# Dense feed-forward down projection rewritten to produce feature-major output in PSUM, with its evacuation, transposes and semaphore counts removed or renumbered

A Trainium2 kernel in raw Bass, reviewed for correctness before it was run.

## The reference

~~~python
import math
import jax, jax.numpy as jnp
from jax import lax
import numpy as np
D_MODEL = 1024
BATCH = 1
SEQ = 256
DEPTH = 2
CONF_WIDTH = 512
CONF_KERNEL = 31
SSM_D_INNER = 1024
SSM_HEADDIM = 64
SSM_HEADS = SSM_D_INNER // SSM_HEADDIM
SSM_GROUPS = 2
SSM_STATE = 128
SSM_CONV = 4
SSM_CHUNK = 128
SSM_XBC = SSM_D_INNER + 2 * SSM_GROUPS * SSM_STATE
ATTN_HEADS = 8
ATTN_HEAD_DIM = 64
ATTN_WIDTH = ATTN_HEADS * ATTN_HEAD_DIM
MOBA_BLOCK = 256
MOBA_TOPK = 3
MOBA_Q_CHUNK = 64
FFN_DENSE = 2816
N_EXPERTS = 8
MOE_TOPK = 2
FFN_EXPERT = 3584
N_BRANCHES = 3
EPS = 1e-6
IN_SPLITS = (2 * CONF_WIDTH, SSM_D_INNER, SSM_XBC, SSM_HEADS, 3 * ATTN_WIDTH, N_BRANCHES * D_MODEL)
IN_WIDTH = 2 * CONF_WIDTH + SSM_D_INNER + SSM_XBC + SSM_HEADS + 3 * ATTN_WIDTH + N_BRANCHES * D_MODEL
kernel_name = 'hybrid_conformer_ssd_moba_moe_block'
def _split(a, sizes):
    idx = np.cumsum(np.array(sizes))[:-1].tolist()
    return jnp.split(a, idx, axis=-1)
def _rmsnorm(x, w):
    xf = x.astype(jnp.float32)
    y = xf * lax.rsqrt(jnp.mean(xf * xf, axis=-1, keepdims=True) + EPS)
    return (y * w.astype(jnp.float32)).astype(x.dtype)
def _layernorm(x, w, b):
    xf = x.astype(jnp.float32)
    mu = jnp.mean(xf, axis=-1, keepdims=True)
    xc = xf - mu
    y = xc * lax.rsqrt(jnp.mean(xc * xc, axis=-1, keepdims=True) + EPS)
    return (y * w.astype(jnp.float32) + b.astype(jnp.float32)).astype(x.dtype)
def _causal_dwconv(x, w, b):
    k = w.shape[0]
    y = lax.conv_general_dilated(
        x, w[:, None, :].astype(x.dtype), window_strides=(1,), padding=((k - 1, 0),),
        dimension_numbers=('NWC', 'WIO', 'NWC'), feature_group_count=x.shape[-1])
    return y + b
def _swiglu(h, wg, wu, wd):
    return (jax.nn.silu(h @ wg) * (h @ wu)) @ wd
def _ssd(x, dt, a, bm, cm, d_skip):
    bsz, s, h, p = x.shape
    g, n = bm.shape[2], bm.shape[3]
    r = h // g
    lc = SSM_CHUNK
    nc = s // lc
    xr = x.reshape(bsz, nc, lc, g, r, p)
    dtr = dt.reshape(bsz, nc, lc, g, r)
    br = bm.reshape(bsz, nc, lc, g, n)
    cr = cm.reshape(bsz, nc, lc, g, n)
    ad = (dtr * a.reshape(g, r)).astype(jnp.float32).transpose(0, 3, 4, 1, 2)
    a_cum = jnp.cumsum(ad, axis=-1)
    xdt = xr * dtr[..., None]
    causal = jnp.tril(jnp.ones((lc, lc), dtype=bool))
    seg = a_cum[..., :, None] - a_cum[..., None, :]
    lmat = jnp.where(causal, jnp.exp(jnp.where(causal, seg, 0.0)), 0.0)
    cb = jnp.einsum('bclgn,bcsgn->bgcls', cr, br)
    y_diag = jnp.einsum('bgrcls,bcsgrp->bclgrp', cb[:, :, None] * lmat, xdt)
    decay_states = jnp.exp(a_cum[..., -1:] - a_cum)
    states = jnp.einsum('bcsgn,bgrcs,bcsgrp->bcgrpn', br, decay_states, xdt)
    chunk_decay = jnp.exp(a_cum[..., -1])
    def step(hstate, inp):
        s_c, d_c = inp
        return hstate * d_c[..., None, None] + s_c, hstate
    h0 = jnp.zeros((bsz, g, r, p, n), dtype=states.dtype)
    _, prev = lax.scan(step, h0, (jnp.moveaxis(states, 1, 0), jnp.moveaxis(chunk_decay, -1, 0)))
    y_off = jnp.einsum('bclgn,cbgrpn,bgrcl->bclgrp', cr, prev, jnp.exp(a_cum))
    y = y_diag + y_off + xr * d_skip.reshape(g, r)[:, :, None]
    return y.reshape(bsz, s, h * p)
def _gated_group_rmsnorm(y, z, w):
    gz = (y * jax.nn.silu(z)).astype(jnp.float32)
    shp = gz.shape
    gg = gz.reshape(shp[:-1] + (SSM_GROUPS, shp[-1] // SSM_GROUPS))
    gg = gg * lax.rsqrt(jnp.mean(gg * gg, axis=-1, keepdims=True) + EPS)
    return (gg.reshape(shp) * w.astype(jnp.float32)).astype(y.dtype)
def _moba(q, k, v):
    bsz, s, h, dh = q.shape
    nb = -(-s // MOBA_BLOCK)
    pad = nb * MOBA_BLOCK - s
    k_eff = min(MOBA_TOPK, nb)
    scale = ATTN_HEAD_DIM ** -0.5
    qt = q.transpose(0, 2, 1, 3)
    kt = jnp.pad(k.transpose(0, 2, 1, 3), ((0, 0), (0, 0), (0, pad), (0, 0)))
    vt = jnp.pad(v.transpose(0, 2, 1, 3), ((0, 0), (0, 0), (0, pad), (0, 0)))
    kb = kt.reshape(bsz, h, nb, MOBA_BLOCK, dh)
    vb = vt.reshape(bsz, h, nb, MOBA_BLOCK, dh)
    kmean = jnp.mean(kb.astype(jnp.float32), axis=3)
    bi = jnp.arange(bsz)[:, None, None, None]
    hi = jnp.arange(h)[None, :, None, None]
    def chunk(i):
        q0 = i * MOBA_Q_CHUNK
        blk = q0 // MOBA_BLOCK
        qc = lax.dynamic_slice_in_dim(qt, q0, MOBA_Q_CHUNK, axis=2)
        qpos = q0 + jnp.arange(MOBA_Q_CHUNK)
        gate = jnp.einsum('bhqd,bhnd->bhqn', qc.astype(jnp.float32), kmean)
        gate = jnp.where(jnp.arange(nb) < blk, gate, -jnp.inf)
        _, top_i = lax.top_k(gate, k_eff)
        valid = jnp.arange(k_eff) < blk
        kg = kb[bi, hi, top_i]
        vg = vb[bi, hi, top_i]
        s_sel = jnp.einsum('bhqd,bhqjkd->bhqjk', qc, kg).astype(jnp.float32) * scale
        s_sel = jnp.where(valid[:, None], s_sel, -jnp.inf)
        s_sel = s_sel.reshape(bsz, h, MOBA_Q_CHUNK, k_eff * MOBA_BLOCK)
        k_own = lax.dynamic_slice_in_dim(kt, blk * MOBA_BLOCK, MOBA_BLOCK, axis=2)
        v_own = lax.dynamic_slice_in_dim(vt, blk * MOBA_BLOCK, MOBA_BLOCK, axis=2)
        kpos = blk * MOBA_BLOCK + jnp.arange(MOBA_BLOCK)
        s_own = jnp.einsum('bhqd,bhkd->bhqk', qc, k_own).astype(jnp.float32) * scale
        s_own = jnp.where(kpos[None, :] <= qpos[:, None], s_own, -jnp.inf)
        prob = jax.nn.softmax(jnp.concatenate([s_sel, s_own], axis=-1), axis=-1).astype(v.dtype)
        p_sel = prob[..., :k_eff * MOBA_BLOCK].reshape(bsz, h, MOBA_Q_CHUNK, k_eff, MOBA_BLOCK)
        p_own = prob[..., k_eff * MOBA_BLOCK:]
        return (jnp.einsum('bhqjk,bhqjkd->bhqd', p_sel, vg)
                + jnp.einsum('bhqk,bhkd->bhqd', p_own, v_own))
    out = lax.map(chunk, jnp.arange(s // MOBA_Q_CHUNK))
    return out.transpose(1, 0, 3, 2, 4).reshape(bsz, s, h * dh)
def _token_mixer(h, w_in, conf_conv_w, conf_conv_b, conf_ln_w, conf_ln_b, conf_out,
                 ssm_conv_w, ssm_conv_b, ssm_dt_bias, ssm_A_log, ssm_D, ssm_norm_w, ssm_out,
                 attn_out, mix_out):
    bsz, s, _ = h.shape
    proj = h @ w_in
    conf_in, z, xbc, dt_raw, qkv, gate_in = _split(proj, IN_SPLITS)
    val, glu_gate = jnp.split(conf_in, 2, axis=-1)
    u = _causal_dwconv(val * jax.nn.sigmoid(glu_gate), conf_conv_w, conf_conv_b)
    u = jax.nn.silu(_layernorm(u, conf_ln_w, conf_ln_b))
    out_a = u @ conf_out
    xbc = jax.nn.silu(_causal_dwconv(xbc, ssm_conv_w, ssm_conv_b))
    xs, bm, cm = _split(xbc, (SSM_D_INNER, SSM_GROUPS * SSM_STATE, SSM_GROUPS * SSM_STATE))
    dt = jax.nn.softplus((dt_raw + ssm_dt_bias).astype(jnp.float32))
    a = -jnp.exp(ssm_A_log.astype(jnp.float32))
    y = _ssd(xs.reshape(bsz, s, SSM_HEADS, SSM_HEADDIM), dt, a,
             bm.reshape(bsz, s, SSM_GROUPS, SSM_STATE), cm.reshape(bsz, s, SSM_GROUPS, SSM_STATE), ssm_D)
    out_b = _gated_group_rmsnorm(y.astype(h.dtype), z, ssm_norm_w) @ ssm_out
    q, k, v = [t.reshape(bsz, s, ATTN_HEADS, ATTN_HEAD_DIM) for t in jnp.split(qkv, 3, axis=-1)]
    out_c = _moba(q, k, v).astype(h.dtype) @ attn_out
    g_a, g_b, g_c = jnp.split(jax.nn.sigmoid(gate_in), 3, axis=-1)
    return (g_a * out_a + g_b * out_b + g_c * out_c) @ mix_out
def _moe(h, router_w, router_b, wg, wu, wd):
    logits = (h @ router_w + router_b).astype(jnp.float32)
    top_v, top_i = lax.top_k(logits, MOE_TOPK)
    top_w = jax.nn.softmax(top_v, axis=-1)
    gates = jnp.sum(top_w[..., None] * jax.nn.one_hot(top_i, N_EXPERTS, dtype=jnp.float32), axis=-2)
    gates = gates.astype(h.dtype)
    out = jnp.zeros_like(h)
    for e in range(N_EXPERTS):
        out = out + gates[..., e:e + 1] * _swiglu(h, wg[e], wu[e], wd[e])
    return out
def setup_inputs(seed: int = 0) -> dict:
    key = jax.random.key(seed)
    ks = jax.random.split(key, 40)
    f32 = jnp.float32
    L = DEPTH
    n_dense = (DEPTH + 1) // 2
    n_moe = DEPTH // 2
    def nrm(k, shape, scale):
        return jax.random.normal(k, shape, f32) * scale
    dt0 = jnp.exp(jax.random.uniform(ks[14], (L, SSM_HEADS), f32, math.log(1e-3), math.log(1e-1)))
    return {
        'x': nrm(ks[0], (BATCH, SEQ, D_MODEL), 1.0),
        'c': nrm(ks[1], (BATCH, D_MODEL), 1.0),
        'norm1_w': 1.0 + nrm(ks[2], (L, D_MODEL), 0.02),
        'norm2_w': 1.0 + nrm(ks[3], (L, D_MODEL), 0.02),
        'ada_w': nrm(ks[4], (L, D_MODEL, 6 * D_MODEL), D_MODEL ** -0.5),
        'ada_b': nrm(ks[5], (L, 6 * D_MODEL), 0.01),
        'w_in': nrm(ks[6], (L, D_MODEL, IN_WIDTH), D_MODEL ** -0.5),
        'conf_conv_w': nrm(ks[7], (L, CONF_KERNEL, CONF_WIDTH), CONF_KERNEL ** -0.5),
        'conf_conv_b': nrm(ks[8], (L, CONF_WIDTH), 0.01),
        'conf_ln_w': 1.0 + nrm(ks[9], (L, CONF_WIDTH), 0.02),
        'conf_ln_b': nrm(ks[10], (L, CONF_WIDTH), 0.01),
        'conf_out': nrm(ks[11], (L, CONF_WIDTH, D_MODEL), CONF_WIDTH ** -0.5),
        'ssm_conv_w': nrm(ks[12], (L, SSM_CONV, SSM_XBC), SSM_CONV ** -0.5),
        'ssm_conv_b': nrm(ks[13], (L, SSM_XBC), 0.01),
        'ssm_dt_bias': dt0 + jnp.log(-jnp.expm1(-dt0)),
        'ssm_A_log': jnp.log(jax.random.uniform(ks[15], (L, SSM_HEADS), f32, 1.0, 16.0)),
        'ssm_D': 1.0 + nrm(ks[16], (L, SSM_HEADS), 0.02),
        'ssm_norm_w': 1.0 + nrm(ks[17], (L, SSM_D_INNER), 0.02),
        'ssm_out': nrm(ks[18], (L, SSM_D_INNER, D_MODEL), SSM_D_INNER ** -0.5),
        'attn_out': nrm(ks[19], (L, ATTN_WIDTH, D_MODEL), ATTN_WIDTH ** -0.5),
        'mix_out': nrm(ks[20], (L, D_MODEL, D_MODEL), D_MODEL ** -0.5),
        'ffn_w_gate': nrm(ks[21], (n_dense, D_MODEL, FFN_DENSE), D_MODEL ** -0.5),
        'ffn_w_up': nrm(ks[22], (n_dense, D_MODEL, FFN_DENSE), D_MODEL ** -0.5),
        'ffn_w_down': nrm(ks[23], (n_dense, FFN_DENSE, D_MODEL), FFN_DENSE ** -0.5),
        'moe_router_w': nrm(ks[24], (n_moe, D_MODEL, N_EXPERTS), D_MODEL ** -0.5),
        'moe_router_b': nrm(ks[25], (n_moe, N_EXPERTS), 0.01),
        'moe_w_gate': nrm(ks[26], (n_moe, N_EXPERTS, D_MODEL, FFN_EXPERT), D_MODEL ** -0.5),
        'moe_w_up': nrm(ks[27], (n_moe, N_EXPERTS, D_MODEL, FFN_EXPERT), D_MODEL ** -0.5),
        'moe_w_down': nrm(ks[28], (n_moe, N_EXPERTS, FFN_EXPERT, D_MODEL), FFN_EXPERT ** -0.5),
        'final_norm_w': 1.0 + nrm(ks[29], (D_MODEL,), 0.02),
    }
def reference(x, c, norm1_w, norm2_w, ada_w, ada_b, w_in, conf_conv_w, conf_conv_b, conf_ln_w,
              conf_ln_b, conf_out, ssm_conv_w, ssm_conv_b, ssm_dt_bias, ssm_A_log, ssm_D, ssm_norm_w,
              ssm_out, attn_out, mix_out, ffn_w_gate, ffn_w_up, ffn_w_down, moe_router_w, moe_router_b,
              moe_w_gate, moe_w_up, moe_w_down, final_norm_w):
    c_act = jax.nn.silu(c)
    for l in range(DEPTH):
        mod = c_act @ ada_w[l] + ada_b[l]
        sh1, sc1, g1, sh2, sc2, g2 = [m[:, None, :] for m in jnp.split(mod, 6, axis=-1)]
        h = _rmsnorm(x, norm1_w[l]) * (1.0 + sc1) + sh1
        mix = _token_mixer(h, w_in[l], conf_conv_w[l], conf_conv_b[l], conf_ln_w[l], conf_ln_b[l],
                           conf_out[l], ssm_conv_w[l], ssm_conv_b[l], ssm_dt_bias[l], ssm_A_log[l],
                           ssm_D[l], ssm_norm_w[l], ssm_out[l], attn_out[l], mix_out[l])
        x = x + g1 * mix
        h = _rmsnorm(x, norm2_w[l]) * (1.0 + sc2) + sh2
        if l % 2 == 0:
            j = l // 2
            f = _swiglu(h, ffn_w_gate[j], ffn_w_up[j], ffn_w_down[j])
        else:
            j = l // 2
            f = _moe(h, moe_router_w[j], moe_router_b[j], moe_w_gate[j], moe_w_up[j], moe_w_down[j])
        x = x + g2 * f
    return _rmsnorm(x, final_norm_w)
_drawn_inputs = setup_inputs
def setup_inputs(seed=0):
    import zlib
    import numpy as np
    out = dict(_drawn_inputs(seed))
    spreads = {}
    factors = {'conf_conv_b': 8.0,
     'conf_ln_b': 8.0,
     'ssm_conv_b': 13.065,
     'ssm_D': 16.803,
     'final_norm_w': 8.587,
     'conf_ln_w': 2.794,
     'ssm_norm_w': 2.67}
    for name, (base, spread) in spreads.items():
        noise = np.random.default_rng([zlib.crc32(name.encode()), seed]).standard_normal(out[name].shape)
        drawn = base * np.exp(spread * noise) if base else spread * noise
        out[name] = __import__('jax').numpy.asarray(drawn.astype(out[name].dtype))
    for name, factor in factors.items():
        out[name] = (out[name] * factor).astype(out[name].dtype)
    return out
~~~

## The kernel before

This version passed the check below.

Parts that the change does not touch are left out, as marked.

~~~python
import concourse.bass as bass
from concourse import mybir
from contextlib import ExitStack
P = 128
D_MODEL, SEQ, DEPTH = 1024, 256, 2
KT = D_MODEL // P
TT = SEQ // P
CONF_WIDTH, CONF_TAPS = 512, 31
CT = CONF_WIDTH // P
HEADS_S, GROUPS = 16, 2
DI = 1024
XT = 12
SSM_TAPS = 4
HEADS_A, DH = 8, 64
IN_WIDTH = 8208
DT_COL = 3584
FFN_DENSE, FFN_EXPERT, EXPERTS = 2816, 3584, 8
EPS = 1e-6
NEG = -1e30
PADC = CONF_TAPS - 1
VAL, GLU, Z, XBC, Q, K, V, GATE = 0, 4, 8, 16, 28, 32, 36, 40
W_CHUNKS = 32
LOOPED = 12
ADA_CHUNKS = 24
ADA_FIRST = 8
SLOTS = 6
ADA_SLOTS = 2
ADA_EARLY = 13
ADA_PAUSE = 17
ADA_BANK = (3, 6)
HALF, QUARTER = 64, 32
SIZES = (QUARTER, HALF, 96, 128, 160, 256)
GD, GE = FFN_DENSE // 256, FFN_EXPERT // 512
UNITS = 6 * GE
EXP_SLOTS = 14
R_N1, R_N2, R_ADA, R_CB, R_LW, R_LB, R_SB, R_SN, R_FN = 0, 8, 16, 64, 68, 72, 76, 88, 96
ROWS = 104
ADA_ORDER = (4, 5, 6, 7, 0, 1, 2, 3)
COLUMNS = (("pcol", DEPTH * ROWS), ("cwcol", DEPTH * CONF_TAPS * CT), ("swcol", DEPTH * SSM_TAPS * XT),
# ... lines 40 to 69 left out
def trunk(nc, x_cols, c_cols, par_cols, final_rows, ada_units, dense_units, moe_units, out):
    fp32, i32 = mybir.dt.float32, mybir.dt.int32
    ALU, ACT, AX = mybir.AluOpType, mybir.ActivationFunctionType, mybir.AxisListType
    ds = bass.ds
    ORDER, PLAN, LAST, FILLS = ring_plan()
    UNIT, AT = expert_units()
    ctx = ExitStack()
    with ctx:
        def sb(name, shape, dt=fp32):
            return ctx.enter_context(nc.sbuf_tensor(name, shape, dt))
        def sem(name):
            return ctx.enter_context(nc.semaphore(name))
# ... lines 82 to 123 left out
        ps = ctx.enter_context(nc.psum_tensor("ps", [P, 8, 512], fp32))
# ... lines 125 to 185 left out
        OTHERS = EXPERTS - 1
# ... lines 187 to 319 left out
        CV0 = 1
        HM0 = 2
        DN0 = 2
        CF0 = 2
        def released(key):
            kind, l, a = key
            if kind == "w":
                return proj_s, W_CHUNKS * l + a + 1
            if kind == "conf":
                return om_s, 16 * l + 2 * a + 2
            if kind == "attn":
                return om_s, 16 * l + 4 + 2 * a + 2
            if kind == "ssm":
                return om_s, 16 * l + 8 + a + 1
            if kind == "mix":
                return om_s, 16 * l + 12 + a + 1
            if kind in "gu":
                return gu_s, 2 * a + 2
            return dn_s, DN0 + a + 1
        def slot_of(key):
            s, n, _ = PLAN[key]
            return s, 16 * n
        def wide(s):
            return ring[:, s, :].rearrange("p (k n) -> p k n", k=8)
        def half(s):
            return ring[:, s, :].rearrange("p (k n) -> p k n", k=4)
        def rows2(s):
            return ring[:, s, :].rearrange("p (j n) -> p j n", j=2)
        def cols4(u):
            return eslot[u % EXP_SLOTS].rearrange("p (k n) -> p k n", k=4)
        def rows1(u):
            return eslot[u % EXP_SLOTS].rearrange("p (j n) -> p j n", j=2)
        def y_bank(tile, t0, rows, c):
            if rows == P:
                return ps[:, 2 + 2 * tile + c, :], slice(512 * c, 512 * (c + 1))
            width, bank = 8 * rows, 4 if tile else 2 + t0 // HALF
            return ps[rows * c:rows * (c + 1), bank, 0:width], slice(width * c, width * (c + 1))
        def token_blocks(n):
# ... lines 358 to 447 left out
        def _(sp):
            for i, a in enumerate(ADA_ORDER):
                sp.dma_start(ada_first[i], ada_units[a]).then_inc(afirst[i], 16)
                if i == 1:
                    sp.dma_start(xT[:, :, :], x_cols.rearrange("p (k n) -> p k n", k=KT)).then_inc(x_in_s, 16)
            for i, key in enumerate(ORDER):
                slot, _, before = PLAN[key]
                if before is not None:
                    sp.wait_ge(*released(before))
                sp.dma_start(ring[:, slot, :], dense_units[i]).then_inc(full[slot], 16)
            def expert_load(expert, u):
                sp.dma_start(eslot[u % EXP_SLOTS], moe_units[ds(expert, 1), u].rearrange("e p n -> p (e n)")
                             ).then_inc(efull[u % EXP_SLOTS], 16)
            for u in range(EXP_SLOTS):
                if u < ADA_SLOTS:
                    sp.wait_ge(apool_s, DEPTH * ADA_CHUNKS - ADA_FIRST)
                elif 3 <= u < 3 + SLOTS:
                    sp.wait_ge(*released(LAST[u - 3]))
# ... lines 466 to 498 left out
        def _(pool):
            g = nc.gpsimd
            g.memset(ident[:, :], 0.0).then_inc(pcst, 1)
            pool.wait_ge(pcst, 1)
            g.affine_select(out=ident[:, :], in_=ident[:, :], compare_op=ALU.not_equal, fill=1.0, base=0,
# ... lines 504 to 517 left out
            def ada_load(n):
                i = n - ADA_FIRST
                slot = (n + 1) % ADA_SLOTS
                if i < ADA_SLOTS:
                    pool.wait_ge(adam_s, ADA_FIRST)
                else:
                    pool.wait_ge(apool_s, i - ADA_SLOTS + 1)
                g.dma_start(aring[:, slot, :], ada_units[n]).then_inc(afull[slot], 16)
            steps = 0
            for n in range(ADA_FIRST, ADA_FIRST + ADA_SLOTS):
                ada_load(n)
            pool.wait_ge(ccol_s, 2)
            for n in range(ADA_FIRST, DEPTH * ADA_CHUNKS):
# ... lines 531 to 535 left out
                if n == ADA_PAUSE:
                    pool.wait_ge(ao_s, 4)
                pool.wait_ge(afull[slot], 16 * ((n - ADA_FIRST) // ADA_SLOTS + 1))
                w = aring[:, slot, :].rearrange("p (k n) -> p k n", k=KT)
                last = g.tensor_tensor(w, w, ccol[:, :].unsqueeze(2).broadcast_to([P, KT, 256]), ALU.mult)
# ... lines 541 to 549 left out
        CONSTS = 7
        @block.tensor
        def _(pe):
# ... lines 553 to 585 left out
            def norm_sums(ni):
# ... lines 587 to 591 left out
                last.then_inc(st_s, 1)
            def ada_transpose(l, q):
                n = (ADA_CHUNKS * l + 2 * q - ADA_FIRST) // 2
                pe.wait_ge(apool_s, 2 * n + 2)
                if l == 0 and n:
                    pe.wait_ge(ared_s, n)
                elif l:
                    pe.wait_ge(ared_s, n - 1)
                for j in range(4):
                    last = nc.tensor.transpose(ps[:, ada_bank(l, q), j * P:(j + 1) * P],
                                               aacc(l, 2 * q + j // 2)[:, (j % 2) * P:(j % 2 + 1) * P], ident[:, :])
                last.then_inc(atr_s, 1)
            def w_chunk(l, n, s, fill, first=False):
                pe.wait_ge(full[s], fill)
                for j in range(2):
# ... lines 607 to 630 left out
            def scores(l, h):
# ... lines 632 to 635 left out
                mm(ps[:, 3 + h % 2, 0:P], q[:, 0:P], k[:, 0:P], start=True, stop=True)
                mm(ps[:, 3 + h % 2, P:P + SEQ], q[:, P:SEQ], k[:, :], start=True, stop=True).then_inc(sc_s, 1)
            def probs_transpose(l, h):
                pe.wait_ge(pr_s, HEADS_A * l + h + 1)
# ... lines 640 to 643 left out
            def pv(l, h):
# ... lines 645 to 650 left out
                mm(ps[p0:p0 + DH, 7, c0 + P:c0 + SEQ], v_tm[:, 1, h * DH:(h + 1) * DH], pT[:, h % 2, SEQ:384],
                   start=False, stop=True).then_inc(pv_s, 1)
            def acum_bcast(l, k):
                hb, cc = k // 2, k % 2
# ... lines 655 to 675 left out
            def out_pair(l, idx, s, view, kk, cols, rhs):
# ... lines 677 to 679 left out
                for j in range(2):
                    for k in range(kk):
                        if idx == 12 and j == 0 and k % 2 == 0:
                            pe.wait_ge(mg_s, 16 * l + 9 + k // 2)
                        last = mm(ps[:, idx % 2, j * SEQ:(j + 1) * SEQ], view(s)[:, k, (cols + j) * P:(cols + j + 1) * P],
                                  rhs[:, k, :], start=(k == 0), stop=(k == kk - 1))
                last.then_inc(om_s, 1)
            def first_gates(g_slot):
                for k in range(KT):
                    pe.wait_ge(h_s, KT + k + 1)
                    for j in range(2):
                        mm(ps[:, j, 0:SEQ], wide(g_slot)[:, k, j * P:(j + 1) * P], hT[:, k, :],
                           start=(k == 0), stop=(k == KT - 1))
            def gate_up(g_slot, u_slot, j, x_src, n, first=False):
                for w, c0 in ((g_slot, 0), (u_slot, SEQ)):
                    if first and w == g_slot:
                        continue
                    for k in range(KT):
                        last = mm(ps[:, j, c0:c0 + n], wide(w)[:, k, j * P:(j + 1) * P], x_src[:, k, 0:n],
                                  start=(k == 0), stop=(k == KT - 1))
                last.then_inc(gu_s, 1)
            def down(slot, b, n, first, stop):
                for j in range(2):
                    for t in range((n + P - 1) // P):
                        rows = min(P, n - t * P)
                        for hf in range(2):
                            dst = ps[0:rows, 2 + 2 * t + hf, :] if rows > HALF else ps[HALF * hf:HALF * hf + rows, 4, :]
                            last = mm(dst, hm[:, b, j, t * P:t * P + rows],
                                      rows2(slot)[:, j, hf * 512:(hf + 1) * 512],
                                      start=(first and j == 0), stop=(stop and j == 1))
                last.then_inc(dn_s, 1)
            for l in range(DEPTH):
                if l == 0:
                    ada_product(0)
                    ada_product(1)
                    pe.wait_ge(cst_s, CONSTS)
                    norm_sums(0)
                    ada_column_sums(0)
                    for q in range(1, ADA_FIRST // 2):
                        ada_product(2 * q)
                        ada_product(2 * q + 1)
                        ada_column_sums(q)
                else:
                    norm_sums(2 * l)
                if l == 0:
                    s, f = slot_of(("w", l, 0))
                    pe.wait_ge(ev_s, W_CHUNKS * l + 1)
                    w_chunk(l, 0, s, f, True)
                    pe.wait_ge(par_s, 16)
                    narrow_partials(wdt[:, l, :, :], HEADS_S)
# ... lines 730 to 764 left out
                for cc in range(TT):
                    mm(ps[:, 2, 336 + cc * HEADS_S:336 + (cc + 1) * HEADS_S], triu[:, :], dts[:, 4, cc, :],
                       start=True, stop=True)
                mm(ps[:, 2, 368:384], ones[:, :], dts[:, 4, 0, :], start=True, stop=True).then_inc(ac_s, 1)
                w_next(19)
                pe.wait_ge(csq_s, l + 1)
# ... lines 771 to 774 left out
                for i in range(12):
# ... lines 776 to 802 left out
                    if i == 4:
                        pe.wait_ge(xd_s, l + 1)
                        for g in range(GROUPS):
                            mm(ps[:, 5 + g, :], b_tm[:, g, :], xdtd[:, g * 512:(g + 1) * 512],
                               start=True, stop=True).then_inc(stt_s, 1)
                        acum_bcast(l, 0)
                    if i >= 5:
# ... lines 810 to 818 left out
                for idx in range(4):
# ... lines 820 to 826 left out
                    if idx == 2:
                        pe.wait_ge(gsq_s, 2 * (l + 1))
                        if l == 0:
                            pe.wait_ge(ared_s, (ADA_CHUNKS - ADA_FIRST) // 2 - 1)
                        for g in range(GROUPS):
                            for k in range(4):
# ... lines 833 to 849 left out
                    out_pair(l, 12 + idx, s, wide, KT, 0, merged)
                norm_sums(2 * l + 1)
                if l == 0:
                    for g in range(GD):
                        gs, gn = slot_of(("g", 0, g))
                        us, un = slot_of(("u", 0, g))
                        pe.wait_ge(full[gs], gn)
                        pe.wait_ge(full[us], un)
                        if g == 0:
                            pe.wait_ge(hm_s, 2)
                            first_gates(gs)
                        for j in range(2):
                            pe.wait_ge(hm_s, 2 * g + j + 1)
                            gate_up(gs, us, j, hT, SEQ, g == 0)
                        if g:
                            dsl, dn = slot_of(("d", 0, g - 1))
                            pe.wait_ge(full[dsl], dn)
                            pe.wait_ge(hm_s, HM0 + 2 * g)
                            down(dsl, (g - 1) % 2, SEQ, g == 1, False)
                        if g:
                            ada_transpose(1, g - 1)
                    dsl, dn = slot_of(("d", 0, GD - 1))
                    pe.wait_ge(full[dsl], dn)
                    pe.wait_ge(hm_s, HM0 + 2 * GD)
                    down(dsl, (GD - 1) % 2, SEQ, False, True)
                    for q in range(GD - 1, ADA_CHUNKS // 2):
                        ada_transpose(1, q)
                    pe.wait_ge(ye_s, 1)
                    pe.wait_ge(ared_s, ADA_CHUNKS - ADA_FIRST // 2)
                    for m in range(KT):
                        pe.wait_ge(cf_s, m + 1)
                        for t in range(TT):
                            last = nc.tensor.transpose(ps[:, 6 + m % 2, t * P:(t + 1) * P],
                                                       ysb[:, t, m * P:(m + 1) * P], ident[:, :])
                        last.then_inc(c_s, 1)
            for m in range(KT):
                last = mm(ps[:, 4 + m // 4, (m % 4) * P:(m % 4 + 1) * P],
                          modc[:, 40 + m:41 + m].broadcast_to([P, P]), ident[:, :], start=True, stop=True)
            last.then_inc(mrow_s, 1)
            pe.wait_ge(mrows_s, 2)
            def turn(m):
                for t in range(TT):
                    last = nc.tensor.transpose(ps[:, 3 + 2 * t + m // 4, (m % 4) * P:(m % 4 + 1) * P],
                                               hT[:, m, t * P:(t + 1) * P], ident[:, :])
                    if m == KT - 1:
                        last.then_inc(htr_s, 1)
            def tile_ready(k):
                pe.wait_ge(h_s, 3 * KT + k + 1)
                if k:
                    turn(k - 1)
            narrow_partials(rw, EXPERTS, tile_ready)
            turn(KT - 1)
            narrow_sums(DEPTH, EXPERTS).then_inc(lg_s, 1)
# ... lines 903 to 916 left out
            for m in range(KT):
                if m >= 2:
                    pe.wait_ge(cf_s, CF0 + KT + m - 1)
                for t in range(TT):
                    pe.wait_ge(p_s, t + 1)
                    last = mm(ps[:, 6 + m % 2, 0:SEQ], h_tm[:, t, m, :], p_early[:, t, :],
                              start=(t == 0), stop=(t == TT - 1))
                last.then_inc(c_s, 1)
            for values, bank in ((token_slot, 3), (token_gate, 2)):
                if bank == 2:
# ... lines 927 to 933 left out
            pe.wait_ge(rk_s, 1)
            def out_bank(t, hf):
                return ps[:, 6 + hf if t == 0 else hf, :]
            def x_rows(t):
                for m in range(KT):
                    mm(out_bank(t, m // 4)[:, (m % 4) * P:(m % 4 + 1) * P], xT[:, m, t * P:(t + 1) * P], ident[:, :],
                       start=(m % 4 == 0), stop=False)
            def scatter(n, step, dst):
                for c in range(2):
                    m = step + 4 * c
                    if n == HALF:
                        r0 = HALF * c
                        mm(dst[c], ysb[r0:r0 + HALF, 0, step * P:(step + 1) * P], pgT[r0:r0 + HALF, 0, :],
                           start=True, stop=True).then_inc(c_s, 1)
                        continue
                    for st in range(n // P):
                        last = mm(dst[c], ysb[:, st, m * P:(m + 1) * P], pgT[:, st, :],
                                  start=(st == 0), stop=(st == n // P - 1))
                    last.then_inc(c_s, 1)
            FORM, TAIL = "form", "tail"
            def expert(n, e, before, finish=False):
                E0, S0, W0, L0 = e * UNITS, e * GE, e * (3 * GE), e * (4 * GE)
                def arrived(key):
                    u = AT[key]
                    pe.wait_ge(efull[u % EXP_SLOTS], e * (16 * (UNITS // EXP_SLOTS)) + 16 * (u // EXP_SLOTS + 1))
                    return u
                def token_step(step):
                    dst = [ps[:, 6 + c, 0:SEQ] for c in range(2)]
                    pe.wait_ge(cf_s, e * PER + CF0 + C1 + 2 * step)
                    with pe.If(e < 1):
                        pe.wait_ge(pl_s, TT)
                        for c in range(2):
                            for t in range(TT):
                                last = mm(dst[c], h_tm[:, t, step + 4 * c, :], p_late[:, t, :],
                                          start=(t == 0), stop=(t == TT - 1))
                            last.then_inc(c_s, 1)
                    with pe.Else():
                        pe.wait_ge(pg_s, e * 2)
                        pe.wait_ge(ye_s, e + 1)
                        by_rows(pe, before, lambda rows: scatter(rows, step, dst))
                        pe.nop()
                def x_rows_early():
                    with pe.If(e > EXPERTS - 2):
                        pe.wait_ge(cf_s, CF0 + C1 + PER * EXPERTS)
                        x_rows(0)
                def tokens_ready(kind, g, h):
                    if kind == "g" and g == 0:
                        pe.wait_ge(xg_s, e * KT + 4 * (h + 1))
                def rows_stationary(n):
                    blocks, width = token_blocks(n), 4 * n
                    def product(kind, g, bank):
                        for t0, rows in blocks:
                            for h in range(2):
                                if t0 == 0:
                                    tokens_ready(kind, g, h)
                                w = cols4(arrived((kind, g, h)) if t0 == 0 else AT[kind, g, h])
                                for k in range(4):
# ... lines 991 to 1192 left out
        def _(act):
            a_ = nc.scalar.activation
            def norm_squares(ni):
                for i in range(KT // 2):
# ... lines 1197 to 1200 left out
                    elif ni == 2:
                        act.wait_ge(cf_s, CF0 + 2 * i + 2)
                    else:
                        act.wait_ge(cf_s, CF0 + 2 * KT + KT * EXPERTS + 2 * i + 2)
                    tiles = slice(i, i + 5, 4) if ni == 2 * DEPTH else slice(2 * i, 2 * i + 2)
                    a_(sq[:, tiles, :], xT[:, tiles, :], ACT.Square).then_inc(sq_s, 1)
            act.dma_start(craw, c_cols[:, :]).then_inc(c_in_s, 16)
            act.wait_ge(c_in_s, 16)
# ... lines 1209 to 1219 left out
            def norm(ni):
# ... lines 1221 to 1224 left out
                if ni == 2 * DEPTH - 1:
                    act.wait_ge(mrow_s, 1)
                    for hf in range(2):
                        a_(mod_rows[:, hf * 512:(hf + 1) * 512], ps[:, 4 + hf, :], ACT.Copy).then_inc(mrows_s, 1)
                if ni == 0:
                    for q in range(1, ADA_FIRST // 2):
# ... lines 1231 to 1237 left out
            def evac(l, n):
                act.wait_ge(proj_s, W_CHUNKS * l + n + 1)
                a_(proj[:, 2 * n:2 * n + 2, :], ps[:, n % 2, :].rearrange("p (a b) -> p a b", a=2),
                   ACT.Copy).then_inc(ev_s, 1)
            def evac_y(n):
                for t0, rows in token_blocks(n):
                    for c in range(max(2, P // rows)):
                        src, cols = y_bank(t0 // P, t0 % P, rows, c)
                        last = a_(ysb[t0 % P:t0 % P + rows, t0 // P, cols], src, ACT.Copy)
                last.then_inc(ye_s, 1)
            for l in range(DEPTH):
                norm(2 * l)
# ... lines 1250 to 1314 left out
                            act.wait_ge(stt_s, 2 * l + g + 1)
                            a_(prev[:, g, :], ps[:, 5 + g, :], ACT.Copy).then_inc(prev_s, 1)
                lmat_exp(7)
                act.wait_ge(ev_s, 2 + W_CHUNKS * (l + 1))
                for g in range(3):
                    a_(proj[:, GATE + 8 * g:GATE + 8 * g + 8, :], proj[:, GATE + 8 * g:GATE + 8 * g + 8, :],
                       ACT.Sigmoid).then_inc(gate_s, 1)
                for g in range(GROUPS):
                    act.wait_ge(yz_s, 4 * l + 2 * g + 2)
                    a_(ysq[:, 4 * g:4 * g + 4, :], proj[:, Z + 4 * g:Z + 4 * g + 4, :], ACT.Square).then_inc(gsq_s, 1)
                act.wait_ge(gv_s, l + 1)
                a_(gr[:, 1, :, :], gr[:, 0, :, :], ACT.Sqrt).then_inc(gsd_s, 1)
                norm(2 * l + 1)
                shift(2 * l + 1, acolw[:, 1, :], modc[:, 24:32])
                if l == 0:
                    for T in range(2 * GD):
                        act.wait_ge(gu_s, T + 1)
                        a_(sil[:, T % 2, :], ps[:, T % 2, 0:SEQ], ACT.Silu).then_inc(sil_s, 1)
                    act.wait_ge(dn_s, DN0 + GD)
                    evac_y(SEQ)
            for t in range(TT):
                act.wait_ge(htr_s, t + 1)
                for hf in range(2):
                    last = a_(h_tm[:, t, 4 * hf:4 * hf + 4, :], ps[:, 3 + 2 * t + hf, :].rearrange("p (m n) -> p m n", m=4),
                              ACT.Copy)
                last.then_inc(htm_s, 1)
            act.wait_ge(re_s, 1)
            a_(rt[:, 8, :, 1:2], rt[:, 8, :, 0:1], ACT.Exp).then_inc(rx_s, 1)
            for m in range(KT):
                act.wait_ge(cf_s, CF0 + KT + m + 1)
                a_(xg[:, m, :], xg_all[:, m, 0:SEQ], ACT.Copy).then_inc(xg_s, 1)
            for i, (rows, bank) in enumerate(((slot_rows, 3), (gate_rows, 2))):
                act.wait_ge(row_s, i + 1)
                a_(rows, ps[:, bank, :].rearrange("p (a b) -> p a b", a=2), ACT.Copy).then_inc(rows_s, 1)
            act.wait_ge(rk_s, 1)
            def expert(n, e, before):
                E0, S0, W0, L0 = e * UNITS, e * GE, e * (3 * GE), e * (4 * GE)
                def rows_silu(g, width):
# ... lines 1353 to 1405 left out
                if n <= HALF:
                    a_(ysb[:, 0, 0:512], ps[:, 2, :], ACT.Copy).then_inc(ye_s, 1)
                else:
                    evac_y(n)
# ... lines 1410 to 1412 left out
            a_(ssq[:, 0, 5:6], ssq[:, 0, 4:5], ACT.Sqrt)
            def final_squares(t, hf):
                act.wait_ge(fin_s, t + 1)
                src = ps[:, 6 + hf if t == 0 else hf, :]
                a_((silx, hst)[hf][:, t, :], src, ACT.Square, accum_out=ssq[:, t, hf:hf + 1]).then_inc(fsq_s, 1)
            def final_sd(t):
                act.wait_ge(fvar_s, t + 1)
# ... lines 1420 to 1427 left out
        def _(dve):
# ... lines 1429 to 1439 left out
            dve.wait_ge(cst_s, 1)
            then_wait(v.tensor_tensor(stk[:, :], ident[:, 0:QUARTER], ident[:, QUARTER:2 * QUARTER], ALU.add))
            then_wait(v.tensor_tensor(stk[:, :], stk[:, :], ident[:, 2 * QUARTER:3 * QUARTER], ALU.add))
            v.tensor_tensor(stk2[:, :], ident[:, 0:HALF], ident[:, HALF:P], ALU.add)
            v.tensor_tensor(stk[:, :], stk[:, :], ident[:, 3 * QUARTER:P], ALU.add).then_inc(stk_s, 1)
            dve.wait_ge(stk_s, 1)
            dve.wait_ge(cst_s, 6)
# ... lines 1447 to 1451 left out
            def bc(ap, n):
                return ap.unsqueeze(1).broadcast_to([P, n, ap.shape[-1]])
            def ada_reduce(l, q, dst):
                dve.wait_ge(atr_s, (ADA_CHUNKS * l + 2 * q - ADA_FIRST) // 2 + 1)
                v.tensor_reduce(dst[:, 4 * q:4 * q + 4],
                                ps[:, ada_bank(l, q), :].rearrange("p (a b) -> p a b", a=4),
                                AX.X, ALU.add).then_inc(ared_s, 1)
            def modulation_bias(l, q0, q1, src):
                dve.wait_ge(ared_s, (ADA_CHUNKS * l + 2 * q1 - ADA_FIRST) // 2)
                c0, c1 = 4 * q0, 4 * q1
                then_wait(v.tensor_tensor(modc[:, c0:c1], src[:, c0:c1], pcol[:, l, R_ADA + c0:R_ADA + c1], ALU.add))
            def first_columns(q1, c0, bank):
                dve.wait_ge(asum_s, q1)
# ... lines 1465 to 1469 left out
            def factor(l, part):
                s0, w0 = (8, R_N1) if part == 0 else (32, R_N2)
                then_wait(v.scalar_tensor_tensor(acolw[:, part, :], modc[:, s0:s0 + KT], 1.0,
                                                 pcol[:, l, w0:w0 + KT], ALU.add, ALU.mult))
            def rms(ni):
# ... lines 1475 to 1484 left out
            def rms_scale(ni):
                for m in range(KT):
                    v.tensor_tensor(sq[:, m, :], xT[:, m, :], rs[:, 2, :], ALU.mult).then_inc(nx_s, 1)
            def head_scores(l, h):
                b, n = h % 2, HEADS_A * l + h
# ... lines 1490 to 1536 left out
            for l in range(DEPTH):
# ... lines 1538 to 1662 left out
                    dve.wait_ge(om_s, 16 * l + 12 + idx + 1)
                    last = residual(l, idx, 16)
                    last.then_inc(mg_s, 1)
                dve.wait_ge(mg_s, 16 * (l + 1))
                rms(2 * l + 1)
                if l == 0:
                    for T in range(2 * GD):
                        g = T // 2
                        dve.wait_ge(sil_s, T + 1)
                        dve.wait_ge(dn_s, g + 1)
                        v.tensor_tensor(hm[:, g % 2, T % 2, :], sil[:, T % 2, :], ps[:, T % 2, SEQ:2 * SEQ],
                                        ALU.mult).then_inc(hm_s, 1)
                        if T % 2 == 0 and T > 2:
                            ada_reduce(1, T // 2 - 2, modn)
                    for q in range(GD - 2, ADA_CHUNKS // 2):
                        ada_reduce(1, q, modn)
                    for m in range(KT):
                        dve.wait_ge(c_s, m + 1)
                        v.scalar_tensor_tensor(xT[:, m, :], ps[:, 6 + m % 2, 0:SEQ], modc[:, 40 + m:41 + m], xT[:, m, :],
                                               ALU.mult, ALU.add).then_inc(cf_s, 1)
                    dve.wait_ge(cf_s, CF0 + KT)
                    modulation_bias(1, 0, ADA_CHUNKS // 2, modn)
            R = [rt[:, i, :, :] for i in range(20)]
            narrow_copy(DEPTH)
            v.tensor_copy(slots[:, 0:SEQ], slot_f[:, :])
            v.tensor_scalar(slots[:, SEQ:2 * SEQ], slot_f[:, :], float(SEQ), None, ALU.add)
            dve.wait_ge(lg_s, 1)
            then_wait(v.tensor_tensor(R[0], ps[:, 2, 0:16].rearrange("p (a b) -> p a b", a=2), bc(rb[:, :], TT), ALU.add))
            then_wait(v.tensor_scalar(R[1], bc(slot_f[:, 0:EXPERTS], TT), -1.0, float(EXPERTS), ALU.mult, ALU.add))
            logits = R[0]
            for pick, (m_, mask_) in enumerate(((2, 10), (3, 11))):
                then_wait(v.tensor_reduce(rt[:, m_, :, 0:1], logits, AX.X, ALU.max))
                then_wait(v.tensor_tensor(R[4], logits, rt[:, m_, :, 0:1].broadcast_to([P, TT, EXPERTS]), ALU.is_equal))
                then_wait(v.tensor_tensor(R[5], R[4], R[1], ALU.mult))
                then_wait(v.tensor_reduce(rt[:, 6, :, 0:1], R[5], AX.X, ALU.max))
                v.tensor_tensor(R[16 + pick], rt[:, 6, :, 0:1].broadcast_to([P, TT, EXPERTS]), R[1], ALU.is_gt)
                then_wait(v.tensor_tensor(R[mask_], R[1], rt[:, 6, :, 0:1].broadcast_to([P, TT, EXPERTS]), ALU.is_equal))
# ... lines 1700 to 1734 left out
            def places():
                then_wait(v.tensor_scalar(place, rank, -2.0, 2.0 * OTHERS - 1.0, ALU.mult, ALU.add))
                then_wait(v.scalar_tensor_tensor(place, rank, 2.0, place, ALU.mult, ALU.min))
                then_wait(v.tensor_tensor(order_m, slot_f[:, 0:OTHERS].unsqueeze(2).broadcast_to(square),
                                          place.unsqueeze(1).broadcast_to(square), ALU.is_equal))
            def placed(values, dst):
                then_wait(v.tensor_tensor(order_t[:, 0, :, :], order_m, values.unsqueeze(1).broadcast_to(square), ALU.mult))
                then_wait(v.tensor_reduce(dst, order_t[:, 0, :, :], AX.X, ALU.add))
            def counts():
                v.tensor_copy(order_c[:, 4, 0:1], order_c[:, 0, 0:1])
# ... lines 1745 to 1775 left out
            for m in range(KT):
                dve.wait_ge(c_s, KT + m + 1)
                v.tensor_copy(xg_all[:, m, 0:SEQ], ps[:, 6 + m % 2, 0:SEQ]).then_inc(cf_s, 1)
                if m < KT - 1:
                    steps_between[m]()
# ... lines 1781 to 1783 left out
            def merge(step, products):
                for c in range(2):
                    m = step + 4 * c
                    dve.wait_ge(c_s, products + 2 * step + c + 1)
                    v.scalar_tensor_tensor(xT[:, m, :], ps[:, 6 + c, 0:SEQ], modc[:, 40 + m:41 + m],
                                           xT[:, m, :], ALU.mult, ALU.add).then_inc(cf_s, 1)
            def expert(n, e, before):
                def token_step(step):
                    with dve.If(e < 1):
                        for c in range(2):
                            dve.wait_ge(c_s, e * PER + C1 + 2 * step + c + 1)
                            v.tensor_copy(xg_all[:, step + 4 * c, SEQ:2 * SEQ], ps[:, 6 + c, 0:SEQ]).then_inc(cf_s, 1)
                    with dve.Else():
                        merge(step, e * PER + C1)
                def next_tokens(after):
                    def tokens(width):
                        first = dve.value_load(first_slot[0:1, ds(e + 1, 1)], min_val=0, max_val=5 * P - width)
                        v.tensor_copy(xg[:, :, 0:width], xg_all[:, :, ds(first, width)]).then_inc(xg_s, KT)
                    by_rows(dve, after, tokens)
                def matrix():
# ... lines 1804 to 1866 left out
                                dve.wait_ge(unit_s, E0 + AT["d", g - 2, 1] + 1)
                            v.tensor_tensor(hmx[:, g % 2, j, 0:n], silx[:, j % 2, 0:n], ps[:, j % 2, SEQ:SEQ + n],
                                            ALU.mult).then_inc(whm_s, 1)
                        if g == 1:
                            after = count_after(dve, e)
                        if 1 <= g <= 4:
                            token_step(g - 1)
                        if g == 5:
                            dve.wait_ge(rows_s, 2)
                            matrix()
                    next_tokens(after)
                    dve.sem_inc(ehm_s, GE)
                    return after
                if n == QUARTER:
                    return quarter_hidden(n)
                return rows_hidden(n) if n <= P else wide_hidden(n)
            expert_loop(dve, expert)
            last_count = dve.value_load(cnt[0:1, EXPERTS:EXPERTS + 1], min_val=0, max_val=SEQ)
            dve.wait_ge(ye_s, EXPERTS + 1)
            dve.wait_ge(mrows_s, 2)
            def modulate(rows):
                if rows == HALF:
                    for hf in range(2):
                        part = slice(HALF * hf, HALF * (hf + 1))
                        last = v.tensor_tensor(ysb[part, 0, 0:512], ysb[part, 0, 0:512],
                                               mod_rows[part, hf * 512:(hf + 1) * 512], ALU.mult)
                else:
                    for st in range(rows // P):
                        last = v.tensor_tensor(ysb[:, st, :], ysb[:, st, :], mod_rows, ALU.mult)
                last.then_inc(ym_s, 1)
            by_rows(dve, last_count, modulate)
            dve.wait_ge(fw_s, 16)
            for t in range(TT):
                dve.wait_ge(fsq_s, 2 * t + 2)
                then_wait(v.tensor_tensor(ssq[:, t, 4:5], ssq[:, t, 0:1], ssq[:, t, 1:2], ALU.add))
                v.tensor_scalar(ssq[:, t, 2:3], ssq[:, t, 4:5], 1.0 / D_MODEL, EPS, ALU.mult, ALU.add).then_inc(fvar_s, 1)
                dve.wait_ge(fsd_s, t + 1)
# ... lines 1904 to 1908 left out
_INS = ['x_cols', 'c_cols', 'par_cols', 'final_rows', 'ada_units', 'dense_units', 'moe_units']
# ... lines 1910 to 1917 left out
def dense_layout(wide, t):
# ... lines 1919 to 1927 left out
    return units
def moe_layout(gate, up, down):
    units = []
    for e in range(EXPERTS):
# ... lines 1932 to 1954 left out
def kernel(**inputs):
# ... lines 1956 to 1970 left out
    for name in _INS:
        a = np.ascontiguousarray(t[name])
        arrays[f"in_{name}"] = a
        args.append(nc.dram_tensor(f"in_{name}", a.shape, mybir.dt.from_np(a.dtype), kind="ExternalInput").ap())
    out = nc.dram_tensor("out_0", (1, SEQ, D_MODEL), mybir.dt.float32, kind="ExternalOutput").ap()
# ... lines 1976 to 1979 left out
~~~

## The change

The layer-0 down projection now uses the weight tile as the stationary operand and `hm` as the moving one, so the sums appear as [feature tile, token] in banks 2 to 5, two tiles to a bank. The residual update reads those sums straight from PSUM. This removes the ScalarE copy to `ysb`, sixteen PE transposes and their waits. The last down step signals `c_s` per feature tile, `released` follows it for the last ring slot, and the `ye_s` thresholds drop by one.

~~~diff
--- before.py
+++ after.py
@@ -334,8 +334,10 @@
             if kind == "mix":
                 return om_s, 16 * l + 12 + a + 1
             if kind in "gu":
                 return gu_s, 2 * a + 2
+            if a == GD - 1:
+                return c_s, KT
             return dn_s, DN0 + a + 1
         def slot_of(key):
             s, n, _ = PLAN[key]
             return s, 16 * n
@@ -697,18 +699,19 @@
                     for k in range(KT):
                         last = mm(ps[:, j, c0:c0 + n], wide(w)[:, k, j * P:(j + 1) * P], x_src[:, k, 0:n],
                                   start=(k == 0), stop=(k == KT - 1))
                 last.then_inc(gu_s, 1)
-            def down(slot, b, n, first, stop):
-                for j in range(2):
-                    for t in range((n + P - 1) // P):
-                        rows = min(P, n - t * P)
-                        for hf in range(2):
-                            dst = ps[0:rows, 2 + 2 * t + hf, :] if rows > HALF else ps[HALF * hf:HALF * hf + rows, 4, :]
-                            last = mm(dst, hm[:, b, j, t * P:t * P + rows],
-                                      rows2(slot)[:, j, hf * 512:(hf + 1) * 512],
-                                      start=(first and j == 0), stop=(stop and j == 1))
-                last.then_inc(dn_s, 1)
+            def down(slot, b, first, stop):
+                for m in range(KT):
+                    for j in range(2):
+                        last = mm(ps[:, 2 + m // 2, (m % 2) * SEQ:(m % 2 + 1) * SEQ],
+                                  rows2(slot)[:, j, m * P:(m + 1) * P], hm[:, b, j, :],
+                                  start=(first and j == 0 and m % 2 == 0), stop=(stop and j == 1),
+                                  skip_group_check=True)
+                    if stop:
+                        last.then_inc(c_s, 1)
+                if not stop:
+                    last.then_inc(dn_s, 1)
             for l in range(DEPTH):
                 if l == 0:
                     ada_product(0)
                     ada_product(1)
@@ -864,25 +867,17 @@
                         if g:
                             dsl, dn = slot_of(("d", 0, g - 1))
                             pe.wait_ge(full[dsl], dn)
                             pe.wait_ge(hm_s, HM0 + 2 * g)
-                            down(dsl, (g - 1) % 2, SEQ, g == 1, False)
+                            down(dsl, (g - 1) % 2, g == 1, False)
                         if g:
                             ada_transpose(1, g - 1)
+                    for q in range(GD - 1, ADA_CHUNKS // 2):
+                        ada_transpose(1, q)
                     dsl, dn = slot_of(("d", 0, GD - 1))
                     pe.wait_ge(full[dsl], dn)
                     pe.wait_ge(hm_s, HM0 + 2 * GD)
-                    down(dsl, (GD - 1) % 2, SEQ, False, True)
-                    for q in range(GD - 1, ADA_CHUNKS // 2):
-                        ada_transpose(1, q)
-                    pe.wait_ge(ye_s, 1)
-                    pe.wait_ge(ared_s, ADA_CHUNKS - ADA_FIRST // 2)
-                    for m in range(KT):
-                        pe.wait_ge(cf_s, m + 1)
-                        for t in range(TT):
-                            last = nc.tensor.transpose(ps[:, 6 + m % 2, t * P:(t + 1) * P],
-                                                       ysb[:, t, m * P:(m + 1) * P], ident[:, :])
-                        last.then_inc(c_s, 1)
+                    down(dsl, (GD - 1) % 2, False, True)
             for m in range(KT):
                 last = mm(ps[:, 4 + m // 4, (m % 4) * P:(m % 4 + 1) * P],
                           modc[:, 40 + m:41 + m].broadcast_to([P, P]), ident[:, :], start=True, stop=True)
             last.then_inc(mrow_s, 1)
@@ -968,9 +963,9 @@
                                           start=(t == 0), stop=(t == TT - 1))
                             last.then_inc(c_s, 1)
                     with pe.Else():
                         pe.wait_ge(pg_s, e * 2)
-                        pe.wait_ge(ye_s, e + 1)
+                        pe.wait_ge(ye_s, e)
                         by_rows(pe, before, lambda rows: scatter(rows, step, dst))
                         pe.nop()
                 def x_rows_early():
                     with pe.If(e > EXPERTS - 2):
@@ -1329,10 +1324,8 @@
                 if l == 0:
                     for T in range(2 * GD):
                         act.wait_ge(gu_s, T + 1)
                         a_(sil[:, T % 2, :], ps[:, T % 2, 0:SEQ], ACT.Silu).then_inc(sil_s, 1)
-                    act.wait_ge(dn_s, DN0 + GD)
-                    evac_y(SEQ)
             for t in range(TT):
                 act.wait_ge(htr_s, t + 1)
                 for hf in range(2):
                     last = a_(h_tm[:, t, 4 * hf:4 * hf + 4, :], ps[:, 3 + 2 * t + hf, :].rearrange("p (m n) -> p m n", m=4),
@@ -1677,9 +1670,10 @@
                     for q in range(GD - 2, ADA_CHUNKS // 2):
                         ada_reduce(1, q, modn)
                     for m in range(KT):
                         dve.wait_ge(c_s, m + 1)
-                        v.scalar_tensor_tensor(xT[:, m, :], ps[:, 6 + m % 2, 0:SEQ], modc[:, 40 + m:41 + m], xT[:, m, :],
+                        v.scalar_tensor_tensor(xT[:, m, :], ps[:, 2 + m // 2, (m % 2) * SEQ:(m % 2 + 1) * SEQ],
+                                               modc[:, 40 + m:41 + m], xT[:, m, :],
                                                ALU.mult, ALU.add).then_inc(cf_s, 1)
                     dve.wait_ge(cf_s, CF0 + KT)
                     modulation_bias(1, 0, ADA_CHUNKS // 2, modn)
             R = [rt[:, i, :, :] for i in range(20)]
@@ -1881,9 +1875,9 @@
                     return quarter_hidden(n)
                 return rows_hidden(n) if n <= P else wide_hidden(n)
             expert_loop(dve, expert)
             last_count = dve.value_load(cnt[0:1, EXPERTS:EXPERTS + 1], min_val=0, max_val=SEQ)
-            dve.wait_ge(ye_s, EXPERTS + 1)
+            dve.wait_ge(ye_s, EXPERTS)
             dve.wait_ge(mrows_s, 2)
             def modulate(rows):
                 if rows == HALF:
                     for hf in range(2):
~~~

## The check

The check is the build for the chip, then a run in the instruction-level simulator with its race detector on. The run must end, and the outputs must be finite and agree with the reference within bounds. The ways it can end:

A. it passes
B. a data race: two accesses to the same memory (SBUF, PSUM or DRAM) that nothing orders, a PSUM bank conflict among them
C. a semaphore race: a wait that different increments can meet, or an increment or clear that is not ordered with a wait and can change what the wait sees
D. deadlock or hang: instructions wait on each other for ever, whether the build finds the cycle, the simulator stops, or the run times out
E. NaN or inf turns up in an output or on the way
F. wrong values: finite, but they differ from the reference by more than the check allows
G. a read of memory that was never written or still holds another tile's data, or an access out of bounds
H. the build refuses the kernel: no space, an operand or instruction that the hardware rules do not allow, or a check of the builder such as low-precision accumulation
I. the chip stops the program with an error

## The review, before the run

**Banks 2 to 5 during the last down step (least trusted).** The writer is PE, into `ps[:, 2 + m // 2, (m % 2) * SEQ:(m % 2 + 1) * SEQ]`. The reader is VectorE, in the `scalar_tensor_tensor` after `dve.wait_ge(c_s, m + 1)`.

- With `stop` true, PE increments `c_s` after the two matmuls of each `m`.
- At `c_s` = 1 VectorE may read bank 2, columns 0:256. PE goes on without a wait to `m` = 1, which writes bank 2, columns 256:512, on the same 128 partitions.
- The same happens for pairs (2,3), (4,5) and (6,7) in banks 3, 4 and 5. Nothing orders the even tile's read against the odd tile's matmuls.
- VectorE is not delayed by other work in any guaranteed way. PE's `ada_transpose(1, 11)` already waits for reduce 9, so only reduces 10 and 11 can stand before merge 0.

The columns are disjoint, but the Trainium skill ("PSUM — Partial Sum Buffer") puts the hazard at bank × quadrant and includes disjoint columns. The old code alternated `6 + m % 2` and waited on `cf_s`. Other visible producers also keep to a bank: `out_pair` and `gate_up` signal once per bank, and `turn` puts the two token tiles in different banks. A wait for `2 * (m // 2) + 2` would have been needed here.

**Accumulation bits.** `start` is set only for the first down step, `j == 0`, even `m`. That clears the bank, and the odd tile's first matmul then overwrites. Later steps add in both halves. `x_rows` already relies on this rule. Safe.

**Counts.**
- `c_s` still gets KT = 8 dense increments, so later thresholds hold.
- `dn_s` ends at 2 + 10 = 12. VectorE's largest wait is `g + 1` = 11, and the ScalarE wait for 13 is gone.
- The last "d" slot waits for `c_s` ≥ 8, after every read of that slot.
- Visible `ye_s` waits fall from `e + 1` to `e` and from 9 to 8, matching eight expert evacuations. An unshown `ye_s` wait left at the old number would hang.

**Moved transposes.** q = 10 needs `ared_s` ≥ 17 (reduce 8, at T = 20). q = 11 needs 18 (reduce 9, after T = 21). Both T values need `gu_s` up to 22, from `gate_up` of g = 10, and `dn_s` ≥ 11, already met by down step 8; reduces 8 and 9 also need `atr_s` ≥ 17 and 18, from `ada_transpose(1, 8)` and `ada_transpose(1, 9)`, and PE issues all of these before q = 10. No cycle.

**Next use of the banks.** Squares for `ni == 2` wait for `cf_s` ≥ `CF0 + 2 * i + 2`. The last square follows all eight merges. If `norm_sums` writes bank 2, its first matmul follows merges 0 and 1, so that is safe; the bank is not shown. The dropped `ared_s` ≥ 20 wait is covered, since VectorE runs its reduces before the merges.

**`hm` and `modc`.** The last reads of `hm` precede `c_s` = 8. `modulation_bias` still waits for `CF0 + KT`. Safe.

**`ysb` initial contents.** The dense `evac_y(SEQ)` filled all of `ysb`. An expert of 96 rows writes only rows 0:96, and one of 160 writes only 32 rows of the second tile. `scatter` and `modulate` read whole 128-row blocks. If `ysb` has its own memory and nothing else fills it, the stale rows were never written, and zero gates do not excuse a read of them. This depends on the unshown allocation, and it comes later than the dense step.

**Shapes and build.** `rows2(slot)[:, j, m * P:(m + 1) * P]` is [128, 128] and `hm[:, b, j, :]` is [128, 256], so the output is [128, 256] and matches `xT[:, m, :]`. `skip_group_check=True` suits two interleaved groups in a bank, provided `mm` passes it on. Numerics are unchanged apart from form.

Chances: A 0.20, B 0.55, C 0.01, D 0.04, E 0.11, F 0.02, G 0.03, H 0.03, I 0.01.

Forecast: B

## The result

The version failed with a data race.

~~~text
PsumBankConflict: PSUM bank conflict (core 0): DVE READ(ps) and the earlier PE WRITE(ps) both use PSUM bank 2, partitions 0-31, and nothing orders them: the earlier instruction is PE instruction #1593 and engine DVE is only synchronized with PE instructions through #1591. Two engines may not access one 2048-byte PSUM bank within the same 32-partition quadrant at the same time, reads included and whether or not their bytes overlap (here partitions 0-127 on PE and 0-127 on DVE): the bank is one single-ported RAM per partition and the hardware does not arbitrate. On trn2 the NEFF runs to completion and NRT reports TRAINIUM_NC_ERROR_TYPE_PSUM_COLLISION (NRT_EXEC_COMPLETED_WITH_ERR, code 1004), a colliding read can return corrupted data and a colliding Activation or DVE write is mostly dropped; measured for every pairing of a PE write, an Activation read or write and a DVE read or write in one block, clean across quadrants and across banks. Order the two with a semaphore wait, or put them on different banks. (neuron-cc's scheduler fences such pairs, in a pass concourse does not run; Tile serializes the accesses to each PSUM bank.)
Prior Instruction I-3134 :  PE Matmult out=[dt.float32@ps_set+1280:[[4096, 128], [1, 256]]] in=[dt.float32@proj_set+256:[[16384, 128], [1, 256]], dt.float32@ring_set+9344:[[12288, 128], [1, 128]]] start_tensor_calc=False stop_tensor_calc=True tile_size=(128, 128) tile_position=(0, 0)  update:S[aux_bank_mm]++1
Current Instruction I-11396 : DVE TensorScalarPtr wait:S[aux_bank_mm]>=1 out=[dt.float32@xT_set:[[2048, 128], [1, 256]]] in=[dt.float32@ps_set+1024:[[4096, 128], [1, 256]], dt.float32@modc_set+40:[[48, 128], [1, 1]], dt.float32@xT_set:[[2048, 128], [1, 256]]] op0=AluOpType.mult reverse0=False op1=AluOpType.add reverse1=False apply_transpose=False is_tensor_scalar_addr=False is_scalar_tensor_tensor=True is_tensor_tensor_scan=False negate_second_output=False  update:S[aux_bank_free]++1
~~~

## The repair

A later version passed the same check. Against the failing version:

~~~diff
--- before.py
+++ after.py
@@ -1664,19 +1664,19 @@
                         dve.wait_ge(sil_s, T + 1)
                         dve.wait_ge(dn_s, g + 1)
                         v.tensor_tensor(hm[:, g % 2, T % 2, :], sil[:, T % 2, :], ps[:, T % 2, SEQ:2 * SEQ],
                                         ALU.mult).then_inc(hm_s, 1)
                         if T % 2 == 0 and T > 2:
                             ada_reduce(1, T // 2 - 2, modn)
                     for q in range(GD - 2, ADA_CHUNKS // 2):
                         ada_reduce(1, q, modn)
                     for m in range(KT):
-                        dve.wait_ge(c_s, m + 1)
+                        dve.wait_ge(c_s, m + 2 - m % 2)
                         v.scalar_tensor_tensor(xT[:, m, :], ps[:, 2 + m // 2, (m % 2) * SEQ:(m % 2 + 1) * SEQ],
                                                modc[:, 40 + m:41 + m], xT[:, m, :],
                                                ALU.mult, ALU.add).then_inc(cf_s, 1)
                     dve.wait_ge(cf_s, CF0 + KT)
                     modulation_bias(1, 0, ADA_CHUNKS // 2, modn)
             R = [rt[:, i, :, :] for i in range(20)]
             narrow_copy(DEPTH)
             v.tensor_copy(slots[:, 0:SEQ], slot_f[:, :])
             v.tensor_scalar(slots[:, SEQ:2 * SEQ], slot_f[:, :], float(SEQ), None, ALU.add)
~~~

## Why

**What the message names.** `ps` has 8 banks of 512 elements, so `ps_set+1280` is bank 2, columns 256:512. That is the destination of `m` = 1 in `ps[:, 2 + m // 2, (m % 2) * SEQ:(m % 2 + 1) * SEQ]`.

- `stop_tensor_calc=True` marks `j` = 1 of the call with `stop` true, so the earlier instruction is the last matmul of `m` = 1 in the final down step. The weight address agrees: 9344 = 4·2048 + 1024 + 128 is ring slot 4, `j` = 1, feature tile 1.
- The VectorE instruction reads `ps_set+1024`, which is bank 2, columns 0:256. It uses `modc_set+40` and `xT_set` at offset 0, so it is the residual update for `m` = 0.
- Its wait is `aux_bank_mm>=1`. By position that semaphore is `c_s`, met by `dve.wait_ge(c_s, m + 1)` with `m` = 0.

**Order of events.** Inside `down`, with `stop` true, PE issues two matmuls for `m` = 0 and increments `c_s` on the second. It then issues two matmuls for `m` = 1 with no wait between. A wait for `c_s` ≥ 1 covers PE work only through the second matmul of `m` = 0. The next two PE instructions in the loop are `j` = 0 and `j` = 1 of `m` = 1. That matches the message: synchronized through #1591, conflicting write at #1593.

The two accesses use different columns, but the rule is per bank and 32-partition quadrant, and both cover partitions 0-127. The change packed two feature tiles into one bank and kept a signal and a wait per tile. The old code placed consecutive tiles in different banks, `6 + m % 2`, and PE waited on `cf_s` before each tile, so a bank was free before it was written again.

The same gap exists for the pairs (2,3), (4,5) and (6,7) in banks 3, 4 and 5. The run stopped at the first pair, so only bank 2 was reported.

**The repair.** One line changes: `dve.wait_ge(c_s, m + 2 - m % 2)`. Its values for `m` = 0 to 7 are 2, 2, 4, 4, 6, 6, 8, 8, where they were 1 to 8. Only the even tiles change; an odd tile already waited for `m + 1`, which is the end of its bank.

Each update now starts after both tiles of its bank are complete, and any matmuls left in this `down` call write other banks. This is a true ordering, because the increment sits on the matmul that finishes the bank. In the passing run the race detector reported no other unordered access.

**What had nothing to do with it.** The repair leaves the rest of the change as it was: the operand order in `down`, the `start` rule for even `m`, `skip_group_check=True`, the moved `ada_transpose` calls, the `released` case for the last slot and the lowered `ye_s` thresholds. The passing run clears them for this check.

**What is not settled.** The runs do not show whether the pairs in banks 3 to 5 would each have been reported alone, nor what the longer wait costs in time. A signal once per bank, with `c_s` renumbered, should also order the accesses (not run).

## On a chip

Yes, where the two accesses overlap in time: the Trainium skill ("PSUM — Partial Sum Buffer") says that two engines on one bank and quadrant are not arbitrated, that the run ends with status 1004, and that a colliding read mostly returns wrong data, even at disjoint columns. Here a bad read would go into `xT`, the residual stream. Whether VectorE arrives early enough to overlap the second tile's matmuls depends on timing, and no chip run is shown.

## The review in hindsight

The forecast was right and the review named the pair that the tool reported: the `m` = 0 read of bank 2 against the `m` = 1 matmuls.

The deciding step was to ask what PE does after `c_s` = 1: "PE goes on without a wait to `m` = 1, which writes bank 2, columns 256:512, on the same 128 partitions." It then applied the rule by bank and quadrant instead of stopping at disjoint columns. The threshold it gave, `2 * (m // 2) + 2`, has the same values as the repair's `m + 2 - m % 2`.

One weakness is the spread of the chances. Apart from the body of the helper `mm`, every line between the `c_s` increments in `down` and the VectorE wait is printed, and none of them orders the two accesses. A chance of 0.20 for a pass was more than that trace allowed.

The suspicion of stale `ysb` rows was correctly marked as resting on an allocation that is not printed. The repaired version leaves that part alone and passes, so it did no harm in this check.

## What to carry to other kernels

When a change packs two results into one PSUM bank, count signals and waits per bank: when reader and writer are different engines on the same quadrants, the read of the first half and the write of the second half need an order, as here by making the reader wait until the second half is finished too. Disjoint columns do not make the accesses safe, since the rule goes by bank and 32-partition quadrant. After each semaphore increment, look at what the producer issues next without a wait, and compute which bank it writes.
